# A change to a kernel

A Trainium2 kernel in raw Bass. Each change is traced through the code before it is run; then its result is given, and at the end why.

## The inputs

From the reference program:

~~~python
D_MODEL = 1024
BATCH = 1
SEQ = 512
DEPTH = 1
GDN_HEADS = 8
GDN_DK = 128
GDN_DV = 128
GDN_CONV = 4
CHUNK = 64
SC_WIDTH = D_MODEL
SC_CONV = 3
D_FF_RAW = (8 * D_MODEL + 2) // 3
D_FF = (D_FF_RAW + 255) // 256 * 256
EPS = 1e-6
N_MOD = 6
QK_W = GDN_HEADS * GDN_DK
V_W = GDN_HEADS * GDN_DV
QKV_W = 2 * QK_W + V_W
Q_OFF = 0
K_OFF = Q_OFF + QK_W
V_OFF = K_OFF + QK_W
Z_OFF = V_OFF + V_W
A_OFF = Z_OFF + V_W
BETA_OFF = A_OFF + GDN_HEADS
SCB_OFF = BETA_OFF + GDN_HEADS
SCC_OFF = SCB_OFF + SC_WIDTH
SCX_OFF = SCC_OFF + SC_WIDTH
GA_OFF = SCX_OFF + SC_WIDTH
GB_OFF = GA_OFF + D_MODEL
IN_COLS = GB_OFF + D_MODEL
DEPTH_2 = 2
N_MIXERS = 4
NORM_EPS = 1e-6
ROPE_THETA = 10000.0
HEAD_DIM = 64
NEG_INF = -1e30
POOL_WINDOWS = (2, 4, 8, 16)
POOL_GROUP = D_MODEL // len(POOL_WINDOWS)
DIFF_HEADS = D_MODEL // (2 * HEAD_DIM)
DIFF_SUBLN_EPS = 1e-5
Q_BLOCK = 128
LRU_WIDTH = D_MODEL
LRU_BLOCKS = D_MODEL // HEAD_DIM
LRU_BLOCK_DIM = LRU_WIDTH // LRU_BLOCKS
LRU_CONV = 4
def setup_inputs(seed=0):
    out = dict(first_inputs(seed))
    for name, value in second_inputs(seed + 1).items():
        if name != "x":
            out[name + "_2"] = value
    return out
def setup_inputs(seed=0):
    import zlib
    import numpy as np
    out = dict(_drawn_inputs(seed))
    spreads = {}
    factors = {'norm1_w': 6.455,
     'gdn_norm_w': 64.0,
     'norm2_w': 64.0,
     'diff_lam_q1_2': 4.619,
     'diff_lam_k1_2': 3.298,
     'diff_lam_k2_2': 2.911,
     'ffn_conv_b_2': 4.737,
     'gdn_a_log': 3.138}
    for name, (base, spread) in spreads.items():
        noise = np.random.default_rng([zlib.crc32(name.encode()), seed]).standard_normal(out[name].shape)
        drawn = base * np.exp(spread * noise) if base else spread * noise
        out[name] = jnp.asarray(drawn.astype(out[name].dtype))
    for name, factor in factors.items():
        out[name] = (out[name] * factor).astype(out[name].dtype)
    return out
~~~

## The kernel

This version passes the check below. Parts that the changes do not touch are left out, as marked.

~~~python
from contextlib import ExitStack
import numpy as np
import concourse.bass as bass
from concourse import mybir
F32, F32R, I32 = mybir.dt.float32, mybir.dt.float32r, mybir.dt.int32
ALU = mybir.AluOpType
ACT = mybir.ActivationFunctionType
AX_X = mybir.AxisListType.X
MULT, ADD, SUB = ALU.mult, ALU.add, ALU.subtract
P = 128
T = 512
D = 1024
# ... lines 13 to 17 left out
UPS = KF // 2
# ... lines 19 to 21 left out
LEVELS = 6
# ... lines 23 to 32 left out
V_CONV, V_SCONV, V_GNW, V_SUB = 128, 224, 248, 249
# ... lines 34 to 45 left out
S_KB, S_KBEG, S_KDEC, S_G = 52, 56, 60, 64
# ... lines 47 to 50 left out
def constants():
# ... lines 52 to 63 left out
    masks = np.zeros((P, LEVELS, P), np.float32)
    for n in range(LEVELS):
# ... lines 66 to 81 left out
    def __init__(self, n0, step=0, i=0):
        self.n0, self.step, self.i = n0, step, i
        self.slot, self.raw = n0 % RING, n0 % 2
        self.before = n0 + step * i
        self.loads = n0 // 2 + (step // 2) * i
    def ahead(self):
        return Tile(self.n0 + RING, self.step, self.i)
# ... lines 89 to 93 left out
    def out(self, j, i):
        b = self.banks[j]
        loop = self.banks.count(b) * i if self.times > 1 else 0
        return b, self.base[b] + self.banks[:j].count(b) + loop
    def after_first(self):
        base = [n + self.banks.count(b) for b, n in enumerate(self.base)]
        return Stage(self.tile0 + self.tiles, self.tiles, base, self.banks, self.times - 1)
class Stream:
    def __init__(self):
        self.tiles, self.outs = 0, [0] * 8
    def stage(self, tiles, banks, times=1):
        s = Stage(self.tiles, tiles, tuple(self.outs), tuple(banks), times)
        self.tiles += tiles * times
        for b in range(8):
            self.outs[b] += s.banks.count(b) * times
        return s
PE_STEPS = ["kv_tokens", "g_rows", "kk_qk", "kb_rows", "x_pairs", "q_tokens"]
DVE_STEPS = ["kss", "decay_arg", "g_left", "kb", "kb_decay", "lower", "u_pairs", "u0", "q_g", "qk"]
ACT_STEPS = ["k_squares", "exp_decay", "exp_g", "exp_g_rows", "exp_last", "exp_left", "x_pairs", "q_squares"]
# ... lines 113 to 123 stand in the diff
    DVE_STEPS += [f"v_new{_n}"] + ([f"state{_n}"] if _n < NC - 1 else [])
PE_STEPS += ["ada_turns", "o_turn"]
DVE_STEPS += ["o_mean", "ada_sum", "ada_f_sum", "ada", "ada_f", "o_scale", "g_col", "o_gate", "o_lo"]
HEAD_FILL = {name: 1 for name in PE_STEPS if name not in ["q_tokens"] + [f"u{_n}" for _n in range(LEVELS - 1)]}
HEAD_FILL.update(kb_rows=2, x_pairs=3, o_turn=2)
LAST_FILL = dict(HEAD_FILL, y1=2, y2=2, y3=2, y4=2, y5=2, v_new0=2, ada_turns=2)
LAST_FILL["w"] = LAST_FILL["u5"] = 1
LAST_FILL["o_turn"] = 40 - (sum(LAST_FILL.values()) - LAST_FILL["o_turn"])
LAST_FILL["tail"] = 8
assert sum(HEAD_FILL.values()) == 32 and sum(LAST_FILL.values()) == 48 and LAST_FILL["o_turn"] in (1, 2, 3)
ATT_PE = ["scores0", "scores1", "v_turn", "scores2", "scores3"] + [f"turn{_q}" for _q in range(NC)] + ["pv", "sums", "rows"]
ATT_ACT = ["exp0", "exp1", "v_hi", "exp2", "turn0", "exp3", "turn1", "turn2", "turn3", "o", "squares", "hi"]
ATT_DVE = ["max0", "neg0"]
for _n in range(NC):
    ATT_DVE += [f"max{_n + 1}", f"neg{_n + 1}"] if _n + 1 < NC else []
    ATT_DVE += ["v_lo"] if _n == 1 else []
    ATT_DVE += [f"recip{_n}", f"lam{_n}", f"second{_n}", f"a{_n}"]
    ATT_DVE += [f"turn_lo{_n - 2}"] if _n >= 2 else []
# ... lines 142 to 145 left out
def ahead_of_heads(steps):
    return 4 if steps is DVE_STEPS else 1
def step(steps, name, h):
    return len(steps) * h + (ahead_of_heads(steps) + 1 + steps.index(name))
def heads(steps, h):
    return len(steps) * h + ahead_of_heads(steps)
def last_head(name, h):
    return heads(DVE_STEPS, h) - len(DVE_STEPS[DVE_STEPS.index(name) + 1:])
def block_kernel(nc, a, out):
# ... lines 155 to 158 left out
    HEAD = stream.stage(8, [0, 1, 0, 7, 1, 0, 6, 1], H - 1)
# ... lines 160 to 189 left out
    with ctx:
# ... lines 191 to 206 left out
        masks = sb("masks", [P, LEVELS, P])
        vec = sb("vec", [P, 4 * P])
# ... lines 209 to 222 left out
        wide = place[0]
        end = nc.sbuf_usable_end // 64 * 64
        ident, ones = cst[:, C_ID:C_ID + P], cst[:, C_ONE:C_ONE + P]
        one_col = cst[:, C_ONE:C_ONE + 1]
        inv_d_col = cst[:, C_INVD:C_INVD + 1]
        x_tok = sb("x_tok", [P, NC, D], at=wide)
        pack = sb("pack", [P, 4, P], at=wide + 16384)
        ada0 = sb("ada0", [P, KD, 2 * D], at=wide + 18432)
        ada0_sum = sb("ada0_sum", [P, 2 * D], at=wide + 18432 + 65536)
        ab_f = sb("ab_f", [P, T], at=wide)
        ab = [sb(f"ab{n}", [P, NC, 2 * H], at=wide + 2048 + 256 * n) for n in range(7)]
        og_hi = sb("og_hi", [P, H, T], F32R, at=end - 65536)
        og_lo = sb("og_lo", [P, H, T], F32R, at=end - 49152)
        sc_out = sb("sc_out", [P, KD, T], at=end - 32768)
        ga_t = sb("ga_t", [P, KD, T], at=end - 16384)
# ... lines 238 to 244 stand in the diff
        assert work + 2048 * len(names) + 4096 + 3072 <= end - 65536
        sc_hi = sb("sc_hi", [P, KD, T], F32R, at=work)
        sc_lo = sb("sc_lo", [P, KD, T], F32R, at=work + 16384)
        gb_t = x
        yb = sb("yb", [P, T], at=work + 32768)
        act_hi = sb("act_hi", [P, KF, T], F32R, at=wide)
        act_lo = sb("act_lo", [P, KF, T], F32R, at=wide + 2048 * KF)
        bands = sb("bands", [P, NC, len(WINDOWS), BAND], at=wide)
        z_tok = sb("z_tok", [P, NC, D], at=wide + 9216)
        shift_z = sb("shift_z", [P, D], at=wide + 25600)
        cross, scaled_sq = tmp[:, 0], tmp[:, 1]
        names = ["swap", "rot", "v_f", "o_s", "o_n", "o_sq"]
        at = {n: sb("at_" + n, [P, T], at=wide + 2048 * j) for j, n in enumerate(names)}
        at.update({n: sb("at_" + n, [P, T], at=wide + 4096 * KF + 2048 * j) for j, n in enumerate(("cos", "sin"))})
        pos_i = sb("pos_i", [P, T], I32, at=wide + 4096 * KF + 4096)
# ... lines 260 to 271 left out
        def bank(b):
            return ps[:, b, :]
        def part_z(v, p):
            return v[:, T * p:T * p + T]
        def chunks(v):
            return v.rearrange("p (n c) -> p n c", n=NC)
        def part(v, n):
            return v[:, P * n:P * n + P]
        def spread(col):
            return col.unsqueeze(2).to_broadcast([P, NC, P])
        def every(tile128):
            return tile128.unsqueeze(1).to_broadcast([P, NC, P])
        def col4(c):
            return small[:, c:c + NC]
# ... lines 286 to 289 left out
        def col(buf, c):
            return buf[:, c:c + 1] if isinstance(c, int) else buf[:, bass.ds(c, 1)]
# ... lines 292 to 300 left out
        out_used = {b: sem(f"out_used{b}") for b in (0, 1, 5, 6, 7)}
# ... lines 302 to 313 left out
        g_pe, g_dve, g_act, g_pool = sem("g_pe"), sem("g_dve"), sem("g_act"), sem("g_pool")
        cv_act, cv_dve, sc_dve = sem("cv_act"), sem("cv_dve"), sem("sc_dve")
# ... lines 316 to 334 left out
        vectors = ((V_C, by_tile(a["c"][0])), (V_BADA, by_tile(a["b_ada"][0])), (V_BADAF, by_tile(a["b_ada_f"])),
# ... lines 336 to 338 left out
                   (V_SCONV, by_row_tile(a["sc_conv_w"][0])), (V_GNW, a["gdn_norm_w"]),
# ... lines 340 to 434 left out
        def _(pool):
            minus_half = small[:, S_HALF:S_HALF + 1].to_broadcast([P, NC])
            done = {"own": 0, "sum": 0}
            def add_square(m):
                if m == 0:
                    nc.gpsimd.tensor_tensor(sq_sum[:], x[:, m], x[:, m], MULT).then_inc(sq_done, 1)
                else:
                    pool.wait_ge(sq_done, done["sum"])
                    nc.gpsimd.tensor_tensor(sq_tmp[:], x[:, m], x[:, m], MULT).then_inc(sq_own, 1)
                    done["own"] += 1
                    pool.wait_ge(sq_own, done["own"])
                    nc.gpsimd.tensor_tensor(sq_sum[:], sq_sum[:], sq_tmp[:], ADD).then_inc(sq_done, 1)
                done["sum"] += 1
            def factor(r):
                pool.wait_ge(n_dve, r + 1)
                nc.gpsimd.tensor_tensor(col4(S_RSTD), col4(S_MS), minus_half, ALU.pow).then_inc(n_pool, 1)
# ... lines 451 to 464 left out
            def head(h, more):
                own = [42 * h + 1]
                def add(dst, a, b, op=ADD):
                    nc.gpsimd.tensor_tensor(dst, a, b, op).then_inc(ada_own, 1)
                    own[0] += 1
                    pool.wait_ge(ada_own, own[0])
                def modulation(j, half):
# ... lines 472 to 480 left out
                    elif more:
                        ada_load(h + 1, 0, half)
                modulation(0, 0)
                pool.wait_ge(g_dve, step(DVE_STEPS, "kss", h))
                nc.gpsimd.tensor_tensor(col4(S_KN), col4(S_KSS), minus_half, ALU.pow).then_inc(g_pool, 1)
                modulation(0, 1)
                pool.wait_ge(g_pe, heads(PE_STEPS, h))
                pool.wait_ge(g_dve, step(DVE_STEPS, "lower", h))
                for n in range(LEVELS):
                    if n >= 2:
                        pool.wait_ge(g_pe, step(PE_STEPS, f"y{n - 2}", h))
                    nc.gpsimd.tensor_tensor(chunks(low_part[n % 2][:]), chunks(gd["low"][:]), every(masks[:, n]), MULT)\
# ... lines 493 to 495 left out
                for n in range(LEVELS + 1, 12):
                    modulation(n // 2, n % 2)
                pool.sem_inc(g_pool, 1)
                pool.wait_ge(g_dve, step(DVE_STEPS, "o_mean", h))
                nc.gpsimd.tensor_tensor(col4(S_ON), col4(S_OMS), minus_half, ALU.pow).then_inc(g_pool, 1)
                pool.wait_ge(g_pe, step(PE_STEPS, "ada_turns", h))
# ... lines 502 to 520 left out
            nc.gpsimd.tensor_tensor(col4(S_POOL), col4(S_MS), minus_half, ALU.pow).then_inc(pl_rstd, 1)
# ... lines 522 to 524 left out
            def att_head(h):
                pool.wait_ge(t_dve, step(ATT_DVE, "mean", h))
                nc.gpsimd.tensor_tensor(col4(S_ON), col4(S_OMS), minus_half, ALU.pow).then_inc(t_pool, 1)
# ... lines 528 to 533 left out
        def _(act):
# ... lines 535 to 546 left out
            def weighted(m):
                b, before = DOWN[0].out(m % 4, m // 4)
                act.wait_ge(out_used[b], before + 1)
                nc.scalar.activation(h_hi[:, m], x[:, m], ACT.Copy, scale=col(wsc[:, W_GAIN], m)).then_inc(pl_hi, 1)
                if m >= 3:
                    act.wait_ge(pl_scaled, m - 2)
                nc.scalar.activation(tmp[:, 2 + m % 2] if m else scaled_sq, x[:, m], ACT.Square,
                                     scale=col(wsc[:, 2], m)).then_inc(pl_sq, 1)
            def shifted(m):
                act.wait_ge(n_t, m + 1)
                nc.scalar.activation(x[:, m], tmp[:, 2 + m % 2], ACT.Identity, bias=col(mod, SHF + m)).then_inc(n_ht, 1)
# ... lines 558 to 561 left out
            def unnormed_hi(r, gain, m):
                nc.scalar.activation(h_hi[:, m], x[:, m], ACT.Copy, scale=col(vec, gain + m)).then_inc(n_hi, 1)
# ... lines 564 to 574 left out
            def final_weighted(m):
# ... lines 576 to 579 left out
                nc.scalar.activation(tmp[:, m % 4], x[:, m], ACT.Copy, scale=col(vec, V_FIN + m)).then_inc(fin_x, 1)
# ... lines 581 to 597 left out
            nc.scalar.activation(cact[:, 0], vec[:, V_C:V_C + KD], ACT.Tanh, scale=0.5).then_inc(pro_act, 1)
# ... lines 599 to 611 left out
            shifted_hi(N_MIX, lambda m: col(mod, SH1 + m))
# ... lines 613 to 620 left out
            def conv_tap(stage, t, i, n, hh):
                b, before = stage.out(t, i)
                act.wait_ge(tile_done, stage.tile(t, i).before + 1)
                nc.scalar.activation(conv_bufs[n][:], bank(b), ACT.Copy, scale=col(vec, hh + (V_CONV + 72 + 8 * n)))\
                  .then_inc(cv_act, 1)
            def conv_tanh(stage, t, i, n, hh):
                b, before = stage.out(t, i)
                act.wait_ge(out_used[b], before + 1)
                if not (isinstance(hh, int) and hh == 0 and n == 0):
                    act.wait_ge(cv_dve, 10 * hh + 3 * n)
                nc.scalar.activation(gd["th"][:], conv_bufs[n][:], ACT.Tanh, scale=0.5).then_inc(cv_act, 1)
            def z_tile(stage, t, i, hh):
# ... lines 633 to 635 left out
                act.wait_ge(cv_dve, 10 * hh + 9)
                nc.scalar.activation(gd["th"][:], bank(b), ACT.Tanh, scale=0.5).then_inc(out_used[b], 1)
            conv_bufs = [gd[n] for n in ("q_s", "k_s", "v_s")]
            conv_tap(QKVZ, 0, 0, 0, 0)
# ... lines 640 to 643 left out
            conv_tap(QKVZ, 1, 0, 1, 0)
            conv_tanh(QKVZ, 1, 0, 1, 0)
            split(QKVZ.tile(1, 0).ahead())
            conv_tap(QKVZ, 2, 0, 2, 0)
# ... lines 648 to 650 left out
            act.sem_inc(g_act, 1)
# ... lines 652 to 658 left out
            def head(stage, i, h):
                more = stage is HEAD
                def ahead(t):
                    split(stage.tile(t, i).ahead())
                def after_pe(name):
                    act.wait_ge(g_pe, step(PE_STEPS, name, h))
                def after_dve(name):
                    act.wait_ge(g_dve, step(DVE_STEPS, name, h))
                def first_gate():
                    b, before = next_tile(stage, 3, i)
                    nc.scalar.activation(dyn(ga_t, h), bank(b), ACT.Tanh, scale=0.5).then_inc(out_used[b], 1)
                after_pe("kv_tokens")
                for n in range(NC):
                    k_sq = nc.scalar.activation(part(gd["y_t"], n), part(bank(2), n), ACT.Square,
                                                accum_out=small[:, S_KSQ + n:S_KSQ + n + 1])
                k_sq.then_inc(g_act, 1)
                after_dve("decay_arg")
                nc.scalar.activation(gd["dec"][:], gd["dec"][:], ACT.Exp).then_inc(g_act, 1)
                nc.scalar.activation(col4(S_EG), head_cols(g_tok, h), ACT.Exp).then_inc(g_act, 1)
                after_dve("g_left")
                nc.scalar.activation(gd["y_t"][:], bank(4), ACT.Exp).then_inc(g_act, 1)
                nc.scalar.activation(col4(S_ELAST), chunks(bank(4))[:, :, P - 1], ACT.Exp).then_inc(g_act, 1)
                nc.scalar.activation(col4(S_ELEFT), col4(S_LEFT), ACT.Exp).then_inc(g_act, 1)
                ahead(0)
                b, before = stage.out(0, i)
                act.wait_ge(tile_done, stage.tile(0, i).before + 1)
# ... lines 685 to 690 stand in the diff
                                                accum_out=small[:, S_QSQ + n:S_QSQ + n + 1])
                q_sq.then_inc(g_act, 1)
# ... lines 693 to 714 stand in the diff
                    if not more and n == 2:
                        first_gate()
                    if not more and n >= 4:
                        second_gate(n - 4)
                after_pe("w")
                nc.scalar.activation(gd["x_t"][:], bank(7), ACT.Copy).then_inc(g_act, 1)
                if more:
                    ahead(5)
                else:
                    second_gate(2)
                    second_gate(3)
                for n in range(NC):
                    after_pe(f"o{n}")
                    nc.scalar.activation(part(gd["q_sq"], n), part(bank(O_BANK[n]), n), ACT.Square,
                                         accum_out=small[:, S_OSQ + n:S_OSQ + n + 1]).then_inc(g_act, 1)
                if more:
# ... lines 731 to 736 left out
                after_dve("o_gate")
                nc.scalar.activation(dyn(og_hi, h), gd["low_d"][:], ACT.Copy).then_inc(g_act, 1)
                if more:
                    ahead(7)
                    act.wait_ge(sc_dve, 3 * h + 3)
# ... lines 742 to 748 left out
            act.wait_ge(g_dve, heads(DVE_STEPS, H))
# ... lines 750 to 769 left out
            def feed_forward(f):
                base = 0 if f == 0 else 2 * UPS + 4 * UPS * (f - 1)
                own = 4 * UPS * (f - 1)
                with act.Fori(0, UPS) as i:
                    for j in range(2):
# ... lines 775 to 777 left out
                        else:
# ... lines 779 to 781 left out
                            nc.scalar.activation(tmp[:, 2 + j], tmp[:, j], ACT.Identity,
                                                 bias=col(vec, 2 * i + (V_FCB + KF * (f - 1) + j)),
                                                 scale=col(vec, 2 * i + (V_FCW[f - 1] + KF + j))).then_inc(f_act, 1)
                            act.wait_ge(f_dve, 4 * i + (own + 2 * j + 2))
# ... lines 786 to 813 left out
            shifted_hi(N_FFN, lambda m: col(mod, SH2 + m))
# ... lines 815 to 850 left out
            def att_head(stage, h, nxt):
# ... lines 852 to 863 left out
                def turned(q):
                    after_pe(f"turn{q}")
                    nc.scalar.activation(at_hi[:, :, P * q:P * q + P], chunks(bank(6 + q % 2)), ACT.Copy).then_inc(t_act, 1)
# ... lines 867 to 921 left out
        def _(dve):
# ... lines 923 to 939 left out
            def unnormed_lo(r, gain, m):
                dve.wait_ge(n_hi, split_base(r) + m + 1)
                nc.vector.scalar_tensor_tensor(h_lo[:, m], x[:, m], col(vec, gain + m), h_hi[:, m].bitcast(F32), MULT, SUB)\
# ... lines 943 to 959 left out
            def mean_squares(r):
                dve.wait_ge(n_pe, 2 * r + 1)
                nc.vector.tensor_scalar(col4(S_MS), bank(2)[:, 0:NC], EPS, None, ADD).then_inc(n_dve, 1)
# ... lines 963 to 987 left out
            for n, rows_in in enumerate(PACK_ROWS):
                copied = nc.vector.tensor_copy(vec[:, P * n:P * n + rows_in], bank(KD - 1)[:, P * n:P * n + rows_in])
# ... lines 990 to 992 left out
            nc.vector.tensor_scalar(small[:, S_GNW:S_GNW + 1], vec[:, V_GNW:V_GNW + 1], 0.5, None, MULT)
            nc.vector.tensor_scalar(small[:, S_SUB:S_SUB + 1], vec[:, V_SUB:V_SUB + 1], 1.0 - LAM_INIT, None, MULT)
# ... lines 995 to 997 left out
            nc.vector.scalar_tensor_tensor(cact[:, 1], cact[:, 0], 1.0, vec[:, V_C:V_C + KD], ADD, MULT).then_inc(pro_dve, 1)
# ... lines 999 to 1006 left out
            for k in range(KD):
# ... lines 1008 to 1014 left out
                if k == 3:
                    dve.wait_ge(x_sq, 1)
                    nc.vector.tensor_scalar(col4(S_MS), col4(S_SQX), 1.0 / D, EPS, MULT, ADD).then_inc(n_dve, 1)
            split(Tile(2))
            dve.wait_ge(pro_pe, 10)
            nc.vector.tensor_tensor(mod[:, 0:16], bank(1)[:, 0:16], vec[:, V_BADA:V_BADA + 16], ADD).then_inc(pro_dve, 1)
            dve.wait_ge(pro_dve, 6)
            nc.vector.scalar_tensor_tensor(wsc[:, 0], mod[:, SC1:SC1 + KD], 1.0, vec[:, V_N1:V_N1 + KD], ADD, MULT)\
              .then_inc(mod_ready, 1)
            dve.wait_ge(mod_ready, 1)
            normed_shift(N_MIX, lambda m: col(wsc[:, 0], m), lambda m: col(mod, SH1 + m))
            split(Tile(3))
            dve.wait_ge(ab_in, 32)
            dve.wait_ge(tile_done, AB.tile(0, 0).before + 1)
            b, before = AB.out(0, 0)
            nc.vector.tensor_scalar(ab_f[0:2 * H], bank(b)[0:2 * H], small[0:2 * H, S_DT:S_DT + 1], None, ADD)\
              .then_inc(out_used[b], 1)
            v, e, s2, s3, s4, s5, s6 = [buf[:] for buf in ab]
            links = [0]
            def link(ins):
# ... lines 1035 to 1045 stand in the diff
                                                   col(vec, hh + (V_CONV + 24 * (3 - d) + 8 * n)), buf[:, d:T], MULT, ADD)\
                      .then_inc(*((cv_dve, 1) if d < 3 else (out_used[b], 1)))
            def conv_silu(n, hh):
                dve.wait_ge(cv_act, 7 * hh + 2 * n + 2)
                nc.vector.scalar_tensor_tensor(conv_bufs[n][:], gd["th"][:], 1.0, conv_bufs[n][:], ADD, MULT).then_inc(cv_dve, 1)
            def z_silu(stage, t, i, hh):
                b, before = stage.out(t, i)
                dve.wait_ge(cv_act, 7 * hh + 7)
                dve.wait_ge(out_used[b], before + 1)
                nc.vector.scalar_tensor_tensor(gd["z_g"][:], gd["th"][:], 1.0, gd["z_g"][:], ADD, MULT).then_inc(cv_dve, 1)
            conv_bufs = [gd[n] for n in ("q_s", "k_s", "v_s")]
            conv_taps(QKVZ, 0, 0, 0, 0)
            dve.wait_ge(ab_pe, 1)
            link(nc.vector.tensor_copy(v, bank(2)[:, 0:2 * H * NC].rearrange("p (n c) -> p n c", n=NC)))
            split(AB.tile(0, 0).ahead())
            conv_silu(0, 0)
# ... lines 1062 to 1076 left out
            conv_taps(QKVZ, 1, 0, 1, 0)
            split(QKVZ.tile(0, 0).ahead())
            conv_silu(1, 0)
# ... lines 1080 to 1085 left out
            link(nc.vector.tensor_tensor(b_tok[:], s3, s4, MULT))
            link(nc.vector.tensor_scalar(bh_tok[:], b_tok[:], 0.5, None, MULT))
            conv_taps(QKVZ, 2, 0, 2, 0)
            dve.wait_ge(ab_pe, 2)
            link(nc.vector.tensor_copy(g_tok[:], bank(3)[:, 0:2 * H * NC].rearrange("p (n c) -> p n c", n=NC)))
            assert links[0] == AB_LINKS
            nc.vector.tensor_copy(col4(S_G), head_cols(g_tok, 0)).then_inc(g_dve, 1)
            dve.wait_ge(g_dve, 1)
            dve.sem_inc(g_dve, ahead_of_heads(DVE_STEPS) - 1)
            conv_silu(2, 0)
            split(QKVZ.tile(1, 0).ahead())
            split(QKVZ.tile(2, 0).ahead())
            z_silu(QKVZ, 3, 0, 0)
            split(QKVZ.tile(3, 0).ahead())
            def head(stage, i, h):
                more = stage is HEAD
# ... lines 1102 to 1118 stand in the diff
                                                       MULT, ADD).then_inc(sc_dve, 1)
                def short_gate():
                    b, before = stage.out(scb, i)
                    dve.wait_ge(tile_done, stage.tile(scb, i).before + 1)
                    dve.wait_ge(sc_dve, 3 * h + 3)
                    nc.vector.tensor_tensor(dyn(sc_out, h), gd["cc"][:], bank(b), MULT).then_inc(out_used[b], 1)
                def after_pe(name):
                    dve.wait_ge(g_pe, step(PE_STEPS, name, h))
                def after_act(name):
                    dve.wait_ge(g_act, step(ACT_STEPS, name, h))
                def own(name):
                    dve.wait_ge(g_dve, step(DVE_STEPS, name, h))
                g_col = head_cols(g_tok, h)
                after_act("k_squares")
                nc.vector.tensor_scalar(col4(S_KSS), col4(S_KSQ), 4 * EPS, None, ADD).then_inc(g_dve, 1)
                after_pe("g_rows")
                for n in range(NC):
                    arg = nc.vector.scalar_tensor_tensor(part(gd["dec"], n), part(bank(4), n), col(g_tok[:, n], h),
                                                         cst[:, C_LOW:C_LOW + P], SUB, ALU.min)
                arg.then_inc(g_dve, 1)
                nc.vector.tensor_tensor(col4(S_LEFT), chunks(bank(4))[:, :, P - 1], g_col, SUB).then_inc(g_dve, 1)
                dve.wait_ge(g_pool, step(POOL_STEPS, "k_norm", h))
                nc.vector.scalar_tensor_tensor(col4(S_KB), col4(S_KN), -1.0, head_cols(b_tok, h + H), MULT, MULT)\
# ... lines 1142 to 1144 left out
                nc.vector.tensor_tensor(gd["low_d"][:], gd["dec"][:], bank(7), MULT).then_inc(g_dve, 1)
                own("kb_decay")
# ... lines 1147 to 1150 left out
                own("lower")
                nc.vector.tensor_tensor(chunks(gd["u_t"][:]), chunks(gd["low"][:]), every(cst[:, C_L1:C_L1 + P]), MULT)\
                  .then_inc(g_dve, 1)
                own("u_pairs")
                nc.vector.tensor_tensor(chunks(gd["u_t"][:]), chunks(gd["u_t"][:]), every(ident), ADD).then_inc(g_dve, 1)
                after_act("exp_g_rows")
                nc.vector.tensor_tensor(gd["q_g"][:], gd["q_s"][:], gd["y_t"][:], MULT).then_inc(g_dve, 1)
                for n in range(NC):
                    qk = nc.vector.scalar_tensor_tensor(part(gd["qk_t"], n), part(bank(6), n), small[:, S_KN + n:S_KN + n + 1],
                                                        part(gd["dec"], n), MULT, MULT)
                qk.then_inc(g_dve, 1)
                ahead(0)
                for n in range(LEVELS):
                    after_pe(f"y{n}")
                    if n == 0:
                        own("q_g")
                    nc.vector.tensor_tensor(chunks(gd["y_t"][:]), chunks(bank(4)), every(ident), ADD).then_inc(g_dve, 1)
                    if n == 1:
                        after_act("q_squares")
                        nc.vector.tensor_scalar(col4(S_QSQ), col4(S_QSQ), P * EPS * 4 * EPS, None, ADD).then_inc(g_dve, 1)
                    if n == 0:
                        after_act("exp_g")
# ... lines 1173 to 1189 stand in the diff
                        ahead(4)
                    if n == LEVELS - 1:
                        break
                    after_pe(f"x{n}")
                    nc.vector.tensor_copy(gd["x_t"][:], bank(5)).then_inc(g_dve, 1)
                    if n == 0:
                        after_act("exp_left")
                        for c in range(NC):
# ... lines 1198 to 1225 stand in the diff
                            nc.vector.tensor_copy(state[:], part(bank(4), 0)).then_inc(g_dve, 1)
# ... lines 1227 to 1235 stand in the diff
                nc.vector.scalar_tensor_tensor(col4(S_OMS), col4(S_OSQ), 1.0 / P, col4(S_QSQ), MULT, ADD).then_inc(g_dve, 1)
                after_pe("ada_turns")
                nc.vector.tensor_reduce(small[:, S_ADA:S_ADA + 4], chunks(bank(2)), AX_X, ADD).then_inc(g_dve, 1)
                nc.vector.tensor_reduce(small[:, S_ADA + 4:S_ADA + 6], chunks(bank(4))[:, 0:2], AX_X, ADD).then_inc(g_dve, 1)
                own("ada_sum")
                nc.vector.tensor_tensor(mod[:, bass.ds(4 * h + 16, 4)], small[:, S_ADA:S_ADA + 4],
                                        vec[:, bass.ds(4 * h + (V_BADA + 16), 4)], ADD).then_inc(g_dve, 1)
                own("ada_f_sum")
                nc.vector.tensor_tensor(mod[:, bass.ds(2 * h + 48, 2)], small[:, S_ADA + 4:S_ADA + 6],
                                        vec[:, bass.ds(2 * h + V_BADAF, 2)], ADD).then_inc(g_dve, 1)
                dve.wait_ge(g_pool, step(POOL_STEPS, "o_norm", h))
                for n in (0, 1):
                    o_n = nc.vector.tensor_tensor(chunks(gd["low"][:])[:, n::2], chunks(bank(O_BANK[n]))[:, n::2],
                                                  spread(col4(S_ON))[:, n::2], MULT)
                o_n.then_inc(g_dve, 1)
                nc.vector.tensor_copy(col4(S_G), head_cols(g_tok, h + 1 if more else h)).then_inc(g_dve, 1)
                if more:
                    ahead(6)
                dve.wait_ge(cv_dve, 10 * h + 10)
# ... lines 1255 to 1258 left out
                if more:
# ... lines 1260 to 1267 left out
            dve.wait_ge(g_dve, heads(DVE_STEPS, H))
            nc.vector.scalar_tensor_tensor(wsc[:, 1], mod[:, SC2:SC2 + KD], 1.0, vec[:, V_N2:V_N2 + KD], ADD, MULT)
            nc.vector.scalar_tensor_tensor(wsc[:, 2], mod[:, SCF:SCF + KD], 1.0, vec[:, V_NF:V_NF + KD], ADD, MULT)
# ... lines 1271 to 1273 left out
            nc.vector.tensor_tensor(wsc[:, W_GAIN], wsc[:, 2], vec[:, V_MIX:V_MIX + KD], MULT)
            nc.vector.scalar_tensor_tensor(wsc[:, W_CROSS], wsc[:, 2], 2.0, shift, MULT, MULT)
            nc.vector.tensor_tensor(wsc[:, W_SQ], shift, shift, MULT)
            nc.vector.tensor_tensor(wsc[:, W_SHIFT], shift, vec[:, V_MIX:V_MIX + KD], MULT).then_inc(mod_ready, 1)
# ... lines 1278 to 1301 left out
            for n in range(KD):
# ... lines 1303 to 1307 left out
                nc.vector.scalar_tensor_tensor(x[:, n], bank(b), col(mod, G1 + n), x[:, n], MULT, ADD).then_inc(out_used[b], 1)
# ... lines 1309 to 1325 left out
            def feed_forward(f):
                base = 0 if f == 0 else 2 * UPS + 4 * UPS * (f - 1)
                own = 4 * UPS * (f - 1)
                with dve.Fori(0, UPS) as i:
                    for j in range(2):
# ... lines 1331 to 1335 left out
                        else:
# ... lines 1337 to 1343 left out
                            nc.vector.scalar_tensor_tensor(g[:, 1:T], gs[:, 0:T - 1], col(vec, 2 * i + (V_FCW[f - 1] + j)),
                                                           g[:, 1:T], MULT, ADD).then_inc(f_dve, 1)
                            dve.wait_ge(f_dve, 4 * i + (own + 2 * j + 1))
                            nc.vector.scalar_tensor_tensor(g[:, 0:T - 1], gs[:, 1:T],
                                                           col(vec, 2 * i + (V_FCW[f - 1] + 2 * KF + j)),
# ... lines 1349 to 1365 left out
                def down():
                    for n in range(KD):
# ... lines 1368 to 1373 left out
                        if f == 0:
                            nc.vector.scalar_tensor_tensor(x[:, n], bank(b), col(mod, G2 + n), x[:, n], MULT, ADD)\
# ... lines 1376 to 1384 left out
                def weighted(m, b, before):
                    dve.wait_ge(out_used[b], before + 1)
                    if m:
                        dve.wait_ge(pl_cross, m)
                        nc.vector.scalar_tensor_tensor(cross, x[:, m], col(wsc[:, W_CROSS], m), cross, MULT, ADD).then_inc(pl_cross, 1)
                    else:
                        nc.vector.tensor_scalar(cross, x[:, m], col(wsc[:, W_CROSS], m), None, MULT).then_inc(pl_cross, 1)
# ... lines 1392 to 1394 left out
                def weighted_lo(m):
                    dve.wait_ge(pl_hi, m + 1)
                    nc.vector.scalar_tensor_tensor(h_lo[:, m], x[:, m], col(wsc[:, W_GAIN], m), h_hi[:, m].bitcast(F32), MULT, SUB)\
# ... lines 1398 to 1406 left out
            normed_shift(N_FFN, lambda m: col(wsc[:, 1], m), lambda m: col(mod, SH2 + m), WO.tile(3, 1).ahead())
# ... lines 1408 to 1419 left out
            def outer(m):
                if m >= 2:
                    dve.wait_ge(n_ht, scaled_base(N_OUT1) + m - 1)
                nc.vector.scalar_tensor_tensor(tmp[:, 2 + m % 2], x[:, m], col(wsc[:, 2], m), bank(3), MULT, MULT).then_inc(n_t, 1)
# ... lines 1424 to 1430 left out
            own = [0]
            def link(ins):
                ins.then_inc(pl_own, 1)
                own[0] += 1
                dve.wait_ge(pl_own, own[0])
            ms = col4(S_MS)
            link(nc.vector.tensor_tensor(ms, bank(2)[:, 8:8 + NC], col4(S_RSTD), MULT))
            link(nc.vector.tensor_tensor(ms, ms, bank(2)[:, 16:16 + NC], ADD))
            link(nc.vector.tensor_tensor(ms, ms, col4(S_RSTD), MULT))
# ... lines 1440 to 1455 left out
            def pooled_in(m):
# ... lines 1457 to 1459 left out
                nc.vector.scalar_tensor_tensor(x[:, m], bank(b), vec[:, V_PSC + m:V_PSC + m + 1], x[:, m], MULT, ADD)\
# ... lines 1461 to 1500 left out
            def att_head(stage, h, nxt):
# ... lines 1502 to 1508 left out
                def own(name):
                    dve.wait_ge(t_dve, step(ATT_DVE, name, h))
                def maxima(q):
# ... lines 1512 to 1515 left out
                    own(f"max{q}")
                    nc.vector.tensor_scalar(small[:, S_NEG + s:S_NEG + s + 2], small[:, S_MAX + s:S_MAX + s + 2], -0.125, None,
                                            MULT).then_inc(t_dve, 1)
                def turn_lo(q):
                    dve.wait_ge(t_act, step(ATT_ACT, f"turn{q}", h))
                    nc.vector.tensor_tensor(at_lo[:, :, P * q:P * q + P], chunks(bank(6 + q % 2)),
                                            at_hi[:, :, P * q:P * q + P].bitcast(F32), SUB).then_inc(t_dve, 1)
                maxima(0)
                for q in range(NC):
# ... lines 1525 to 1532 left out
                    own(f"recip{q}")
                    nc.vector.tensor_tensor(small[:, S_L + s:S_L + s + 1], small[:, S_REC + s + 1:S_REC + s + 2],
                                            small[:, S_LAM:S_LAM + 1], MULT).then_inc(t_dve, 1)
                    own(f"lam{q}")
                    nc.vector.tensor_scalar(pr[:, 1], pr[:, 1], small[:, S_L + s:S_L + s + 1], None, MULT).then_inc(t_dve, 1)
                    own(f"second{q}")
# ... lines 1539 to 1565 left out
                nc.vector.tensor_scalar(col4(S_OMS), bank(7)[:, 0:NC], SUBLN_EPS, None, ADD).then_inc(t_dve, 1)
# ... lines 1567 to 1603 left out
        def _(pe):
# ... lines 1605 to 1724 left out
            pe.sem_inc(g_pe, 1)
            product(QKVZ, 3, 0, h_hi, h_lo)
            def head(stage, i, h, fills):
                q_s, k_s, v_s, x_t, y_t, u_t = [gd[n] for n in ("q_s", "k_s", "v_s", "x_t", "y_t", "u_t")]
                filled = [0]
                def fill(name):
                    for _ in range(fills.get(name, 0)):
                        t, q = divmod(filled[0], 4)
                        quarter(stage, t, t, i, q)
                        filled[0] += 1
                def after_dve(name):
                    pe.wait_ge(g_dve, step(DVE_STEPS, name, h))
                def after_act(name):
                    pe.wait_ge(g_act, step(ACT_STEPS, name, h))
                def by_chunk(b, lhs, rhs, turned=False):
                    for n in range(NC):
                        if turned:
                            ins = turn(part(bank(b), n), part(lhs, n))
                        else:
                            ins = nc.tensor.matmul(part(bank(b), n), part(lhs, n), part(rhs, n), start=True, stop=True)
                    return ins
                fill("kv_tokens")
                pe.wait_ge(cv_dve, 10 * h + 9)
                pe.wait_ge(g_dve, last_head("o_scale", h))
                by_chunk(2, k_s, None, True)
                by_chunk(3, v_s, None, True).then_inc(g_pe, 1)
                fill("g_rows")
                pe.wait_ge(g_dve, last_head("g_col", h))
                rows_of(4, S_G).then_inc(g_pe, 1)
                fill("kk_qk")
                pe.wait_ge(g_dve, last_head("o_gate", h))
                by_chunk(5, k_s, k_s)
                by_chunk(6, k_s, q_s).then_inc(g_pe, 1)
                fill("kb_rows")
                after_dve("kb")
                rows_of(7, S_KB).then_inc(g_pe, 1)
                fill("x_pairs")
                after_dve("u0")
                after_act("exp_last")
                by_chunk(4, u_t, None, True).then_inc(g_pe, 1)
                by_chunk(7, q_s, None, True).then_inc(g_pe, 1)
                for n in range(LEVELS):
                    fill(f"y{n}")
                    pe.wait_ge(g_pool, step(POOL_STEPS, f"mask{n}", h))
                    if n:
                        after_dve(f"x{n - 1}")
# ... lines 1771 to 1785 stand in the diff
                    b, before = stage.out(3, i)
                    pe.wait_ge(out_used[b], before + 1)
                by_chunk(7, gd["k_beg"], u_t).then_inc(g_pe, 1)
                for n in range(NC):
                    fill(f"v_new{n}")
                    v_new = nc.tensor.matmul(part(bank(2), n), part(u_t, n), part(gd["v_b"], n), start=True, stop=n == 0)
                    if n:
                        after_act("w")
                        after_dve(f"state{n - 1}")
                        v_new = nc.tensor.matmul(part(bank(2), n), part(x_t, n), state[:], start=False, stop=True)
                    v_new.then_inc(g_pe, 1)
                    fill(f"o{n}")
                    after_dve(f"v_new{n}")
                    if n >= 2:
                        after_act(f"o_squares{n - 2}")
                    if n:
                        nc.tensor.matmul(part(bank(O_BANK[n]), n), part(gd["q_g"], n), state[:], start=True, stop=False)
                    o = nc.tensor.matmul(part(bank(O_BANK[n]), n), part(gd["qk_t"], n), part(y_t, n), start=n == 0, stop=True)
                    if n < NC - 1:
                        o = nc.tensor.matmul(part(bank(4), 0), part(gd["k_dec"], n), part(y_t, n), start=True, stop=True)
                    o.then_inc(g_pe, 1)
                fill("ada_turns")
# ... lines 1808 to 1810 left out
                t.then_inc(g_pe, 1)
                fill("o_turn")
# ... lines 1813 to 1815 left out
                after_dve("o_scale")
                by_chunk(7, gd["low"], None, True).then_inc(g_pe, 1)
                fill("tail")
# ... lines 1819 to 1822 left out
            pe.wait_ge(g_dve, heads(DVE_STEPS, H))
# ... lines 1824 to 1957 left out
            def att_head(stage, h, nxt):
                filled = [0]
                def fill(name):
                    for _ in range((ATT_FILL if nxt else ATT_LAST).get(name, 0)):
                        if nxt:
                            t, q = divmod(filled[0], 4)
                            quarter(stage, t, t, 0, q)
                        else:
                            projection(*divmod(filled[0], H - 1))
                        filled[0] += 1
                pe.wait_ge(rp_dve, roped(2 * h + 2))
                for q in range(NC):
# ... lines 1970 to 1981 left out
                    fill(f"scores{q}")
                for q in range(NC):
# ... lines 1984 to 1988 left out
                    fill(f"turn{q}")
# ... lines 1990 to 1995 left out
                fill("pv")
# ... lines 1997 to 2000 left out
                fill("sums")
                pe.wait_ge(t_pool, h + 1)
                rows_of(6, S_ON).then_inc(t_pe, 1)
                fill("rows")
# ... lines 2005 to 2022 left out
    arrays.update(const_tile=tile, const_masks=masks, const_bands=bands)
# ... lines 2024 to 2029 left out
~~~

## The check

Each version is built for the chip and then run in the instruction-level simulator with its race detector on. The run must end, and the outputs must be finite and agree with the reference within bounds. A version can fail by a data race, a semaphore race, a deadlock, NaN or inf, wrong values, a read of memory that it has not written, or a refusal by the build. The simulator fills memory that was never written with NaN and refuses most reads of bytes that still belong to an earlier tile.

## Change 1, to the kernel above

~~~diff
--- before.py
+++ after.py
@@ -113,11 +113,11 @@
 POOL_STEPS = ["k_norm"] + [f"mask{_n}" for _n in range(LEVELS)] + ["ada", "o_norm"]
 for _n in range(LEVELS):
     _x = [f"x{_n}"] if _n < LEVELS - 1 else []
-    PE_STEPS += [f"y{_n}"] + _x + [f"u{_n}"]
+    PE_STEPS += [f"y{_n}"] + ([f"u{_n - 1}"] if _n else []) + _x
     ACT_STEPS += [f"u{_n}"]
-    DVE_STEPS += [f"y{_n}"] + (["kbeg_scale", "v_beta", "k_beg"] if _n == 0 else ["q_sum"] if _n == 1 else []) + _x
-    DVE_STEPS += ["k_dec"] if _n == 0 else []
-PE_STEPS += ["w"]
+    DVE_STEPS += [f"y{_n}"] + (["kbeg_scale", "v_beta"] if _n == 0 else ["q_sum"] if _n == 1 else []) + _x
+    DVE_STEPS += ["k_dec"] if _n == 0 else ["k_beg"] if _n == 3 else []
+PE_STEPS += [f"u{LEVELS - 1}", "w"]
 ACT_STEPS += ["w"] + [f"o_squares{_n}" for _n in range(NC)] + ["o_hi"]
 for _n in range(NC):
     PE_STEPS += [f"v_new{_n}", f"o{_n}"]
@@ -238,7 +238,7 @@
         names = ["q_s", "k_s", "v_s", "z_g", "th", "cc", "dec", "low_d", "low", "qk_t", "q_g", "u_t", "x_t",
                  "y_t", "k_beg", "k_dec", "v_b", "q_sq", "dia"]
         gd = {n: sb("gd_" + n, [P, T], at=work + 2048 * j) for j, n in enumerate(names)}
-        gd["cx"] = gd["th"]
+        gd["cx"] = gd["dec"]
         low_part = (gd["low_d"], gd["dia"])
         ada_w = sb("ada_w", [P, 2, KD // 2, P], at=work + 2048 * len(names))
         ada_s = sb("ada_s", [P, 6, P], at=work + 2048 * len(names) + 4096)
@@ -685,6 +685,10 @@
                 nc.scalar.activation(gd["cc"][:], bank(b), ACT.Copy).then_inc(out_used[b], 1)
                 after_pe("x_pairs")
                 nc.scalar.activation(gd["x_t"][:], bank(4), ACT.Copy).then_inc(g_act, 1)
+                if more:
+                    after_dve("q_g")
+                    act.wait_ge(g_act, step(ACT_STEPS, "x_pairs", h))
+                    conv_tap(stage, 1, i, 0, h + 1)
                 after_pe("q_tokens")
                 for n in range(NC):
                     q_sq = nc.scalar.activation(part(gd["q_sq"], n), part(bank(7), n), ACT.Square, scale=(P * EPS) ** 0.5,
@@ -693,22 +697,16 @@
                 for n in range(LEVELS):
                     after_pe(f"u{n}")
                     nc.scalar.activation(gd["u_t"][:], bank(6), ACT.Copy).then_inc(g_act, 1)
-                    if more and n == 0:
-                        after_dve("q_g")
-                        conv_tap(stage, 1, i, 0, h + 1)
-                        ahead(1)
+                    if more and n in (0, 2, 4):
+                        ahead(n // 2 + 1)
                     if more and n == 1:
                         conv_tanh(stage, 1, i, 0, h + 1)
                         conv_tap(stage, 2, i, 1, h + 1)
-                        ahead(2)
-                    if more and n == 2:
+                    if more and n == 3:
                         conv_tanh(stage, 2, i, 1, h + 1)
-                    if more and n == 3:
                         conv_tap(stage, 3, i, 2, h + 1)
-                        ahead(3)
-                    if more and n == 4:
+                    if more and n == LEVELS - 1:
                         conv_tanh(stage, 3, i, 2, h + 1)
-                    if more and n == LEVELS - 1:
                         ahead(4)
                     if not more and n <= 1:
                         ahead(n + 1)
@@ -1035,11 +1033,11 @@
                 ins.then_inc(ab_dve, 1)
                 links[0] += 1
                 dve.wait_ge(ab_dve, links[0])
-            def conv_taps(stage, t, i, n, hh):
+            def conv_taps(stage, t, i, n, hh, taps=(1, 2, 3)):
                 b, before = stage.out(t, i)
                 buf = conv_bufs[n]
                 dve.wait_ge(cv_act, 7 * hh + 2 * n + 1)
-                for d in (1, 2, 3):
+                for d in taps:
                     if d > 1:
                         dve.wait_ge(cv_dve, 10 * hh + 3 * n + d - 1)
                     nc.vector.scalar_tensor_tensor(buf[:, d:T], bank(b)[:, 0:T - d],
@@ -1102,17 +1100,19 @@
                 scx, scb = (4, 5) if more else (1, 2)
                 def ahead(t):
                     split(stage.tile(t, i).ahead())
-                def short_conv():
+                def short_in():
                     b0, before0 = stage.out(0, i)
                     b, before = stage.out(scx, i)
-                    dve.wait_ge(cv_dve, 10 * h + (19 if more else 10))
                     dve.wait_ge(out_used[b0], before0 + 1)
                     dve.wait_ge(tile_done, stage.tile(scx, i).before + 1)
                     nc.vector.tensor_tensor(gd["cx"][:], gd["cc"][:], bank(b), MULT).then_inc(out_used[b], 1)
-                    dve.wait_ge(out_used[b], before + 1)
-                    nc.vector.tensor_scalar(gd["cc"][:], gd["cx"][:], col(vec, h + (V_SCONV + 16)), None, MULT)\
-                      .then_inc(sc_dve, 1)
-                    for d in (1, 2):
+                def short_tap(d):
+                    b, before = stage.out(scx, i)
+                    if d == 0:
+                        dve.wait_ge(out_used[b], before + 1)
+                        nc.vector.tensor_scalar(gd["cc"][:], gd["cx"][:], col(vec, h + (V_SCONV + 16)), None, MULT)\
+                          .then_inc(sc_dve, 1)
+                    else:
                         dve.wait_ge(sc_dve, 3 * h + d)
                         nc.vector.scalar_tensor_tensor(gd["cc"][:, d:T], gd["cx"][:, 0:T - d],
                                                        col(vec, h + (V_SCONV + 8 * (2 - d))), gd["cc"][:, d:T],
@@ -1173,17 +1173,18 @@
                         nc.vector.tensor_tensor(col4(S_KBEG), col4(S_KB), col4(S_EG), MULT).then_inc(g_dve, 1)
                         nc.vector.tensor_tensor(chunks(gd["v_b"][:]), chunks(bank(3)), spread(head_cols(bh_tok, h + H)), MULT)\
                           .then_inc(g_dve, 1)
-                        own("kbeg_scale")
-                        nc.vector.tensor_tensor(chunks(gd["k_beg"][:]), chunks(bank(2)), spread(col4(S_KBEG)), MULT)\
-                          .then_inc(g_dve, 1)
                     if more and n == 1:
-                        conv_taps(stage, 1, i, 0, h + 1)
+                        conv_taps(stage, 1, i, 0, h + 1, (1,))
                     if more and n == 2:
-                        conv_silu(0, h + 1)
+                        ahead(1)
                     if more and n == 3:
+                        conv_taps(stage, 2, i, 1, h + 1, (2,))
+                    if more and n == 4:
                         ahead(2)
-                    if more and n == 4:
-                        conv_taps(stage, 3, i, 2, h + 1)
+                    if more and n == LEVELS - 1:
+                        conv_taps(stage, 3, i, 2, h + 1, (2, 3))
+                        short_in()
+                        conv_silu(2, h + 1)
                     if not more and n == 1:
                         ahead(1)
                     if not more and n == LEVELS - 1:
@@ -1198,28 +1199,39 @@
                             k_dec = nc.vector.scalar_tensor_tensor(part(gd["k_dec"], c), part(bank(2), c), small[:, S_KN + c:S_KN + c + 1],
                                                                    small[:, S_ELEFT + c:S_ELEFT + c + 1].to_broadcast([P, P]), MULT, MULT)
                         k_dec.then_inc(g_dve, 1)
+                    if n == 3:
+                        own("kbeg_scale")
+                        nc.vector.tensor_tensor(chunks(gd["k_beg"][:]), chunks(bank(2)), spread(col4(S_KBEG)), MULT)\
+                          .then_inc(g_dve, 1)
                     if more and n == 1:
-                        ahead(1)
+                        conv_taps(stage, 1, i, 0, h + 1, (2, 3))
                     if more and n == 2:
-                        conv_taps(stage, 2, i, 1, h + 1)
+                        conv_silu(0, h + 1)
+                        conv_taps(stage, 2, i, 1, h + 1, (1,))
                     if more and n == 3:
+                        conv_taps(stage, 2, i, 1, h + 1, (3,))
+                    if more and n == 4:
                         conv_silu(1, h + 1)
-                    if more and n == 4:
-                        ahead(3)
+                        conv_taps(stage, 3, i, 2, h + 1, (1,))
                     if not more and n == 0:
-                        short_conv()
+                        short_in()
+                        for d in (0, 1, 2):
+                            short_tap(d)
                     if not more and n == 1:
                         short_gate()
                     if not more and n in (2, 3):
                         ahead(n)
-                if more:
-                    conv_silu(2, h + 1)
-                    short_conv()
                 for n in range(NC):
                     after_pe(f"v_new{n}")
                     nc.vector.tensor_copy(part(gd["y_t"], n), part(bank(2), n)).then_inc(g_dve, 1)
                     if more and n == 0:
+                        ahead(3)
+                    if more and n == 1:
+                        short_tap(2)
+                    if more and n == 2:
                         ahead(4)
+                    if more and n == 3:
+                        ahead(5)
                     if n < NC - 1:
                         after_pe(f"o{n}")
                         if n == 0:
@@ -1227,9 +1239,11 @@
                         else:
                             nc.vector.scalar_tensor_tensor(state[:], state[:], small[:, S_ELAST + n:S_ELAST + n + 1],
                                                            part(bank(4), 0), MULT, ADD).then_inc(g_dve, 1)
+                    if more and n == 0:
+                        short_tap(0)
+                        short_tap(1)
                     if more and n == 1:
                         short_gate()
-                        ahead(5)
                     if not more and n < 3:
                         ahead(5 + n)
                 after_act(f"o_squares{NC - 1}")
@@ -1771,15 +1785,16 @@
                     else:
                         after_act("x_pairs")
                     by_chunk(4, low_part[n % 2], x_t).then_inc(g_pe, 1)
-                    fill(f"x{n}")
-                    if n == LEVELS - 1:
-                        fill(f"u{n}")
+                    if n:
+                        by_chunk(6, x_t, None, True).then_inc(g_pe, 1)
+                    fill(f"x{n}" if n < LEVELS - 1 else f"u{n}")
                     after_dve(f"y{n}")
                     if n:
                         after_act(f"u{n - 1}")
                     if n < LEVELS - 1:
                         by_chunk(5, u_t, y_t).then_inc(g_pe, 1)
-                    by_chunk(6, y_t, u_t).then_inc(g_pe, 1)
+                    else:
+                        by_chunk(6, y_t, u_t).then_inc(g_pe, 1)
                 fill("w")
                 after_act(f"u{LEVELS - 1}")
                 if stage is HEAD:
~~~

### Trace

1. Hunks in order.
   - Step lists: PE emits `u{n-1}` after `y{n}`, and `u5` before `w`. DVE's `k_beg` moves from level 0 to after `x3`.
   - `gd["cx"]` becomes an alias of `dec` instead of `th`.
   - ACT: `conv_tap(stage, 1, i, 0, h + 1)` moves before `after_pe("q_tokens")`. The `ahead`, tanh and tap calls are re-spaced.
   - `conv_taps` gains `taps`.
   - `short_conv` is split into `short_in` and `short_tap(d)`, and its wait on `cv_dve` is dropped.
   - DVE level loop and state loop: taps, silus and `ahead` calls are redistributed, and `k_beg` moves.
   - PE: `u0` to `u4` become transposes of `x_t` into bank 6, issued after the next `y`.

2. Algebra of the new `u`. The removed line computed `by_chunk(6, y_t, u_t)`, which is y^T u. The kept line `by_chunk(5, u_t, y_t)` gives u^T y, copied by DVE into `x_t`. The transpose of that is y^T u, so the values agree. Level 5 has no x, and its else branch keeps the old product.

3. PE counts. The list from y0 reads y0, x0, y1, u0, x1, ..., y5, u4, u5, w. The code increments at n=0: y0, x0; at n=1: y1, u0, x1; at n=5: y5, u4, then u5. They match. The set of names is unchanged, so `HEAD_FILL` still sums to 32, and `fill(f"x{n}" if n < LEVELS - 1 else f"u{n}")` spends the same names in the same order.

4. Does the early transpose overwrite bank 6 before its readers finish? For n=1 the reader is DVE's `qk`, earlier in DVE order than `x0`, and PE waits `after_dve(f"x{n - 1}")`. For n=3 the reader is ACT's u1 copy, covered by `after_act(f"u{n - 1}")` at n=2. At n=5, u5 follows the u4 copy by the same line. `x_t` is overwritten by DVE only after `after_pe(f"x{n}")`, which counts past u{n-1}; the Trainium skill's TensorE page says matmuls complete in program order. ACT writes `u_t` after u{n}, which comes after x{n}'s read of `u_t`. These hold.

5. DVE counts. n=0: y0, kbeg_scale, v_beta, x0, k_dec. n=1: y1, q_sum, x1. n=3: y3, x3, k_beg. They equal the new list. `k_beg` reads bank 2, which PE next writes at `v_new0`. PE's u5 waits on y5, later than k_beg, so both `w`'s read and the bank 2 overwrite are ordered.

6. `cv_dve` for head h+1, relative to 10(h+1): conv 0 taps give 1 and 2, silu 3; conv 1 taps give 4 and 5, silu 6; conv 2 taps give 7 and 8, silu 9. The order run is (1,) at n=1, (2,3) after x1, silu 0 and (1,) after x2, (2,) at n=3, (3,) after x3, silu 1 and (1,) after x4, then (2,3) and silu 2 at n=5. Each wait `10 * hh + 3 * n + d - 1` names the preceding increment. `cv_act` stays tap0, tanh0, tap1, tanh1, tap2, tanh2: values 1 to 6.

7. Can these block each other? DVE's silu 0 after x2 needs tanh0, issued by ACT after u1. PE's u1 follows y2, which needs DVE's x1, already issued. Silu 1 after x4 needs tanh1 after u3; PE's u3 follows y4, which needs x3. Silu 2 at n=5 needs tanh2 after u5; u5 needs y5, incremented before the taps. No cycle appears in the printed lines. The definitions of `split` and `quarter` are left out.

8. The `cx` alias. In HEAD, `short_in` writes `dec` at n=5; the last reader of the old `dec` is `qk`, on DVE before level 0. The next `decay_arg` follows `short_tap(2)` and `short_gate`, whose wait on `sc_dve` for `3 * h + 3` covers `short_tap(2)`. The dropped `cv_dve` wait guarded `th`, no longer shared. `short_tap(0)` waits `out_used[b], before + 1`, which is `short_in`'s completion; taps 1 and 2 wait on `sc_dve`. This settles.

9. The moved `conv_tap`. It writes `conv_bufs[0]`, and `conv_bufs = [gd[n] for n in ("q_s", "k_s", "v_s")]`, so the target is `q_s`. Who still reads the old `q_s`? DVE's `q_g`, PE's `kk_qk`, and PE's `by_chunk(7, q_s, None, True).then_inc(g_pe, 1)`, which is step `q_tokens`.

10. Waits in front of the write: `after_pe("x_pairs")`, `after_dve("q_g")`, `act.wait_ge(g_act, step(ACT_STEPS, "x_pairs", h))`, and `tile_done` for tile 1. With h=0, `x_pairs` is PE index 4, value 1+1+4 = 6; `q_tokens` is value 7. ACT therefore passes at 6.

11. Does another wait imply 7? `q_g` on DVE waits on `exp_g_rows` and on earlier PE steps such as `g_rows`; nothing before it names `q_tokens`. The `g_act` wait covers ACT's own work through its copy into `x_t`, and nothing of PE's `q_tokens`. Tile 1's eight quarters end with `fill("x_pairs")` (1+1+1+2+3 = 8), issued before PE's x_pairs, so `tile_done` gives nothing later. `after_pe("q_tokens")` now comes after the tap.

12. So ACT's write of all of `q_s` and PE's four transposing reads of `q_s` are unordered. In the removed placement, `after_pe(f"u{n}")` at n=0, a later count, closed exactly this. In HEAD iterations `more` is true, so the pair exists in heads 0 to 6. The queues are independent; the Trainium skill's overview says unsynchronised concurrent access to one memory is a real hazard.

13. Remaining places. Bank 7's tile 3 fill starts at y2, after PE has waited ACT's u0, itself after `q_squares`. `short_in` uses tile 4, whose last quarter is in `fill("u5")`, ahead of PE's wait for y5. Nothing else is found.

14. Weighing: the transposed `u`, the counts and the redistributed taps hold. The unguarded write to `q_s` is missing an edge on every schedule, whatever values happen to result. The race detector is forecast to report ACT's conv tap against PE's `q_tokens` read in the first head.

Verdict before the run: it fails with a data race (chance of passing: 4 in 100).

### Result

The version failed with a data race.

~~~text
RaceCondition: Single-core race (core 0)
WRITE(gd_q_s_87) without proper synchronization with prior op READ(gd_q_s_87) which is PE instruction #266, but this WRITE is only synchronized with PE instructions through #265.
Prior Instruction I-6184 :  PE Matmult out=[dt.float32@ps_set+3584:[[4096, 128], [1, 128]]] in=[dt.float32@cst_55_set:[[648, 128], [1, 128]], dt.float32@gd_q_s_87_set:[[512, 128], [1, 128]]] start_tensor_calc=True stop_tensor_calc=True is_transpose=True tile_size=(128, 128) tile_position=(0, 0) 
Current Instruction I-1674 : ACT Activation out=[dt.float32@gd_q_s_87_set:[[512, 128], [1, 512]]] in=[dt.float32@ps_set+512:[[4096, 128], [1, 512]], 0, dt.float32@vec_57_set:R[Activation_tmp_1672][[512, 128], [1, 1]], 0] func=ActivationFunctionType.Copy  update:S[cv_act]++1
~~~

## Trying a fix

Steps 9 to 12 already found this. `ps_set+3584` is 7 * 512, chunk 0 of bank 7: PE #266 is the first `q_tokens` turn, and #265 closes `x_pairs`. ACT's I-1674, the Copy from bank 1 (`+512`) into `q_s`, waits for 6 where 7 is needed.

~~~diff
--- before.py
+++ after.py
@@ -686,9 +686,9 @@
                 after_pe("x_pairs")
                 nc.scalar.activation(gd["x_t"][:], bank(4), ACT.Copy).then_inc(g_act, 1)
+                after_pe("q_tokens")
                 if more:
                     after_dve("q_g")
                     act.wait_ge(g_act, step(ACT_STEPS, "x_pairs", h))
                     conv_tap(stage, 1, i, 0, h + 1)
-                after_pe("q_tokens")
                 for n in range(NC):
                     q_sq = nc.scalar.activation(part(gd["q_sq"], n), part(bank(7), n), ACT.Square, scale=(P * EPS) ** 0.5,
~~~

The increment of `q_tokens` sits on its fourth turn, so all reads of `q_s` precede the tap, which still runs ahead of the squares and `u0`. PE issues `q_tokens` right after `x_pairs` without a wait between them, so no cycle arises; no count or buffer changes. The other tap targets, `k_s` and `v_s`, were read long before. The remaining risk is a second fault in the redistributed `ahead` calls, whose `split` is left out. Chance of passing: 85 in 100.

The patched version passed the check.

The run confirms that waiting for `q_tokens` before the tap clears the race and that no second fault appears; the patched version was not run on a chip. It cures the fault. It gives up only the overlap of the tap with those four transposes, and keeps the tap ahead of the squares and `u0`. A place inside the level loop, at n=0, would also be ordered, but later. That #265 "closes `x_pairs`" is likely, since `turn` is left out.

## Why change 1 failed

The rule comes from the Trainium skill's overview page: engines are independent, and unsynced access to one memory is a real hazard. A write into a reused buffer must therefore be ordered, by a direct wait or through a chain of waits, after the last read of the old contents on every other engine.

In the first kernel the tap sat inside the level loop, behind both `after_pe("q_tokens")` and `after_pe(f"u{n}")` at n=0. In change 1 ACT's copy into `x_t` stands between the wait for `x_pairs` and the tap, but it orders nothing on PE.

The trace in hindsight. The verdict was right, and steps 9 to 12 decided it. Recounted, the values 6 and 7, the eight quarters by `fill("x_pairs")`, tile 3 starting at `y2`, and the `cv_dve` and `g_pe` orders stand. One wording in step 11 needs care: "Tile 1's eight quarters" are the eight of tiles 0 and 1, four each by `divmod(filled[0], 4)`; the conclusion does not change. Step 11's "nothing before it names `q_tokens`" passed over left-out DVE lines ahead of `q_g`; the message settles it. Step 7 openly left `split` and `quarter` unseen. The patched version keeps the transposed `u`, the `dec` alias and the redistributed taps, so what steps 2 to 8 and 13 accepted raised no complaint in the simulator.

To carry over. When a write into a reused buffer is moved earlier on one engine's queue, list every engine's remaining readers of the old contents and check that the waits still ahead of the write order it after the last of them, directly or through another engine.
